# A change to a kernel

A Trainium2 kernel in Tile. Each change is traced through the code before it is run; then its result is given, and at the end why.

## The inputs

From the reference program:

~~~python
D_MODEL = 1024
BATCH = 1
SEQ = 256
DEPTH = 2
N_HEADS = 16
HEAD_DIM = D_MODEL // N_HEADS
D_FF = 4 * D_MODEL
N_A_LAYERS = DEPTH // 2
N_B_LAYERS = DEPTH - N_A_LAYERS
MOBA_BLOCK = 256
MOBA_TOPK = 3
MOBA_Q_CHUNK = 16
FOX_Q_BLOCK = 128
RMS_EPS = 1e-6
NEG_INF = -1e30
DEPTH_2 = 1
EXPAND = 2
D_MIX = EXPAND * D_MODEL
D_SSD = D_MIX // 2
D_MLA = D_MIX - D_SSD
SSD_HEAD_DIM = 64
SSD_HEADS = D_SSD // SSD_HEAD_DIM
SSD_GROUPS = 2
SSD_HPG = SSD_HEADS // SSD_GROUPS
SSD_STATE = 128
CONV_WIDTH = 4
CHUNK = 128
MLA_HEADS = 8
QK_NOPE = 64
QK_ROPE = 32
QK_DIM = QK_NOPE + QK_ROPE
V_HEAD = D_MLA // MLA_HEADS
Q_LORA = 384
KV_LORA = 256
ROPE_THETA = 10000.0
Q_BLOCK = 128
D_FF_2 = 2816
N_MOD = 9
EPS = 1e-6
D_CONV = D_SSD + 2 * SSD_GROUPS * SSD_STATE
IN_WIDTHS = (D_SSD, D_SSD, SSD_GROUPS * SSD_STATE, SSD_GROUPS * SSD_STATE,
             SSD_HEADS, Q_LORA, KV_LORA, QK_ROPE)
D_IN_PROJ = sum(IN_WIDTHS)
IN_SPLITS = tuple(int(v) for v in np.cumsum(IN_WIDTHS)[:-1])
def setup_inputs(seed=0):
    out = dict(first_inputs(seed))
    for name, value in second_inputs(seed + 1).items():
        if name != "x":
            out[name + "_2"] = value
    return out
def setup_inputs(seed=0):
    import zlib
    import numpy as np
    out = dict(_drawn_inputs(seed))
    spreads = {}
    factors = {'attn_norm': 8.0,
     'kv_norm': 8.0,
     'mlp_norm': 3.275,
     'final_norm': 2.708,
     'conv_b_2': 7.442,
     'd_skip_2': 7.442,
     'ssd_norm_w_2': 3.302,
     'q_norm_w_2': 8.0,
     'kv_norm_w_2': 3.142,
     'mla_norm_w_2': 3.257,
     'norm_ffn2_2': 3.438}
    for name, (base, spread) in spreads.items():
        noise = np.random.default_rng([zlib.crc32(name.encode()), seed]).standard_normal(out[name].shape)
        drawn = base * np.exp(spread * noise) if base else spread * noise
        out[name] = __import__('jax').numpy.asarray(drawn.astype(out[name].dtype))
    for name, factor in factors.items():
        out[name] = (out[name] * factor).astype(out[name].dtype)
    return out
~~~

## The kernel

This version passes the check below. Parts that the changes do not touch are left out, as marked.

~~~python
import math
from contextlib import ExitStack
import concourse.bass as bass
import concourse.tile as tile
from concourse import mybir
from concourse._compat import with_exitstack
from concourse.bass_isa import ReduceOp
F32 = mybir.dt.float32
F32R = mybir.dt.float32r
I32 = mybir.dt.int32
AF = mybir.ActivationFunctionType
OP = mybir.AluOpType
AX = mybir.AxisListType
S = 256
D = 1024
H = 16
NEG = -1e30
EPS = 1e-6
TP = 128
F2 = 2816
D_CONV = 1536
INV_FREQ = [10000.0 ** (-i / 16.0) for i in range(16)]
@with_exitstack
def kernel_body(ctx: ExitStack, tc: tile.TileContext, a: dict, out: bass.AP):
    nc = tc.nc
    PE, ACT, DVE, POOL = nc.tensor, nc.scalar, nc.vector, nc.gpsimd
    const = ctx.enter_context(tc.tile_pool(name="const", bufs=1))
    rawp = ctx.enter_context(tc.tile_pool(name="rawp", bufs=5))
    whp = ctx.enter_context(tc.tile_pool(name="whp", bufs=5))
    res = ctx.enter_context(tc.tile_pool(name="res", bufs=1))
    b4 = ctx.enter_context(tc.tile_pool(name="b4", bufs=6))
    s2 = ctx.enter_context(tc.tile_pool(name="s2", bufs=3))
    adap = ctx.enter_context(tc.tile_pool(name="adap", bufs=2))
    tiny = ctx.enter_context(tc.tile_pool(name="tiny", bufs=24))
    dram = ctx.enter_context(tc.tile_pool(name="dram", bufs=1, space=bass.MemoryType.DRAM))
    psa = ctx.enter_context(tc.tile_pool(name="psa", bufs=4, space=bass.MemoryType.PSUM))
    psm = ctx.enter_context(tc.tile_pool(name="psm", bufs=4, space=bass.MemoryType.PSUM))
    def acc_ps(shape=(TP, 512)):
        return psa.tile(list(shape), F32, tag="acc", name="acc")
    def mm_ps(shape=(TP, 512)):
        return psm.tile(list(shape), F32, tag="mm", name="mm")
    def tp_ps(shape=(TP, 4, TP)):
        return psm.tile(list(shape), F32, tag="mm", name="tp")
    BUFS = {"x": 4, "q": 12, "m": 10, "ra": 3, "rb": 4, "pr": 4, "pT": 5, "gm": 2}
    def sb(tag, shape=(TP, 512), dt=F32, name=None):
        return s2.tile(list(shape), dt, tag=tag, name=name or tag, bufs=BUFS[tag])
    def big(shape=(TP, D), name="b"):
        return b4.tile(list(shape), F32, tag="b", name=name)
    def tt(shape, name="t", dt=F32):
        return tiny.tile(list(shape), dt, tag="t", name=name)
    def f(ap):
        return ap.bitcast(F32)
    ident = const.tile([TP, TP], F32)
    POOL.memset(ident, 0.0)
    POOL.affine_select(out=ident, in_=ident, pattern=[[-1, TP]], compare_op=OP.not_equal,
                       fill=1.0, base=0, channel_multiplier=1)
    ones = const.tile([TP, TP], F32)
    POOL.memset(ones, 1.0)
    upper = const.tile([TP, TP], F32)
    POOL.affine_select(out=upper, in_=ones, pattern=[[1, TP]], compare_op=OP.is_ge,
                       fill=0.0, base=0, channel_multiplier=-1)
    after = const.tile([TP, TP], F32)
    POOL.affine_select(out=after, in_=ones, pattern=[[-1, TP]], compare_op=OP.is_gt,
                       fill=0.0, base=0, channel_multiplier=1)
    dist = const.tile([TP, S], F32)
    POOL.iota(dist, pattern=[[-1, S]], base=TP, channel_multiplier=1, allow_small_or_imprecise_dtypes=True)
    POOL.affine_select(out=dist, in_=dist, pattern=[[-1, S]], compare_op=OP.is_ge, fill=1e32,
                       base=TP, channel_multiplier=1)
    mask = const.tile([TP, S], F32)
    POOL.memset(mask, 0.0)
    POOL.affine_select(out=mask, in_=mask, pattern=[[-1, S]], compare_op=OP.is_ge, fill=NEG,
                       base=TP, channel_multiplier=1)
    minus_half = const.tile([TP, 1], F32)
    POOL.memset(minus_half, -0.5)
    h = [res.tile([TP, D], F32, name=f"h{t}") for t in range(2)]
    def columns(n, parts, eng):
        rows = sb("ra", (TP, TP), name="rows")
        r = 0
        for src in parts:
            m = src.shape[0]
            eng.dma_start(rows[r:r + m, :], src)
            r += m
        c = const.tile([TP, n], F32, name=f"cols{n}")
        p = tp_ps((TP, n))
        PE.transpose(p, rows[0:n, :], ident[0:n, 0:n])
        DVE.tensor_copy(c, p)
        return c
    nc.sync.dma_start(h[0], a["x"][0, 0:TP, :])
    cols0 = columns(16, [a["attn_norm"].rearrange("l (k p) -> (l k) p", p=TP)], nc.sync)
    cols1 = columns(24, [a["mlp_norm"].rearrange("l (k p) -> (l k) p", p=TP),
                         a["kv_norm"].rearrange("(k p) -> k p", p=TP)], nc.gpsimd)
    g_attn = [cols0[:, 0:8], cols0[:, 8:16]]
    g_mlp = [cols1[:, 0:8], cols1[:, 8:16]]
    g_kv = cols1[:, 16:24]
    def weights(w, r0, nk, c0, n, gain=None):
        got = []
        step = max(1, 1024 // n)
        for k0 in range(0, nk, step):
            m = min(step, nk - k0)
            raw = rawp.tile([TP, m, n], F32, tag="raw", name="raw")
            r = r0 + k0 * TP
            nc.sync.dma_start(raw, w[r:r + m * TP, c0:c0 + n].rearrange("(k p) f -> p k f", p=TP))
            hi = whp.tile([TP, m, n], F32R, tag="wh", name="wh")
            lo = whp.tile([TP, m, n], F32R, tag="wl", name="wl")
            if gain is None:
                ACT.copy(hi, raw)
                DVE.tensor_tensor(lo, raw, f(hi), op=OP.subtract)
            else:
                for k in range(m):
                    g = gain[:, k0 + k:k0 + k + 1]
                    ACT.mul(hi[:, k], raw[:, k], g)
                    DVE.scalar_tensor_tensor(out=lo[:, k], in0=raw[:, k], scalar=g, in1=f(hi[:, k]),
                                             op0=OP.mult, op1=OP.subtract)
            got += [(hi[:, k], lo[:, k]) for k in range(m)]
        return got
    def pair(tag, shape=(TP, 512)):
        return sb(tag, shape, F32R, tag + "h"), sb(tag, shape, F32R, tag + "l")
    def split(hi, lo, src):
        ACT.copy(hi, src)
        DVE.tensor_tensor(lo, src, f(hi), op=OP.subtract)
    def transposed(blocks, tag):
        got = []
        for i in range(0, len(blocks), 4):
            part = blocks[i:i + 4]
            hi, lo = pair(tag, (TP, len(part), TP))
            transposed_into(hi, lo, part)
            got += [(hi[:, j, :], lo[:, j, :]) for j in range(len(part))]
        return got
    def transposed_into(hi, lo, blocks):
        p = tp_ps((TP, len(blocks), TP))
        for j, b in enumerate(blocks):
            PE.transpose(p[:, j, :], b, ident)
        split(hi, lo, p)
    def new_xT():
        return [pair("x", (TP, 4, S)) for _ in range(2)]
    def by_t(xT, t):
        return [(x[0][:, j, t * TP:(t + 1) * TP], x[1][:, j, t * TP:(t + 1) * TP]) for x in xT for j in range(4)]
    def product_T(ps, xT, chunks):
        for k, (wh, wl) in enumerate(chunks):
            xh, xl = (z[:, k % 4, :] for z in xT[k // 4])
            for i in range(2 * len(ps)):
                c = slice(i * TP, (i + 1) * TP)
                o = ps[i // 2][:, i % 2, :]
                PE.matmul(o, lhsT=wh[:, c], rhs=xh, start=k == 0 and i % 2 == 0, stop=False)
                PE.matmul(o, lhsT=wh[:, c], rhs=xl, start=False, stop=False)
                PE.matmul(o, lhsT=wl[:, c], rhs=xh, start=False, stop=k == len(chunks) - 1 and i % 2 == 1)
    def hidden_part(q):
        hi, lo = pair("m", (TP, 2, S))
        split(hi, lo, q)
        return [(hi[:, j, :], lo[:, j, :]) for j in range(2)]
    def tok(hT, t):
        return [(x[:, t * TP:(t + 1) * TP], y[:, t * TP:(t + 1) * TP]) for x, y in hT]
    def product(p, xT, chunks, first=True, last=True):
        n = len(xT)
        for k in range(n):
            (xh, xl), (wh, wl) = xT[k], chunks[k]
            PE.matmul(p, lhsT=xh, rhs=wh, start=first and k == 0, stop=False)
            PE.matmul(p, lhsT=xh, rhs=wl, start=False, stop=False)
            PE.matmul(p, lhsT=xl, rhs=wh, start=False, stop=last and k == n - 1)
    def by_k(*chunks):
        return [x for c in chunks for x in c]
    def mean_square(parts, n, eps=EPS):
        ss = tt((TP, len(parts)), "ss")
        for i, x in enumerate(parts):
            junk = sb("ra", name="junk")
            ACT.activation(out=junk[:, 0:x.shape[1]], in_=x, func=AF.Square, scale=n ** -0.5,
                           accum_out=ss[:, i:i + 1])
        v = tt((TP, 1), "v")
        if len(parts) == 2:
            DVE.tensor_scalar(v, ss[:, 0:1], ss[:, 1:2], eps, op0=OP.add, op1=OP.add)
        else:
            DVE.tensor_scalar(v, ss, eps, None, op0=OP.add)
        return v
    def rsqrt(v):
        y = tt((TP, 1), "y")
        POOL.tensor_tensor(y, v, minus_half, op=OP.pow)
        return y
    def halves(x):
        return [x[:, 0:512], x[:, 512:1024]]
    def row_bc(src, n, pool_tile):
        nc.sync.dma_start(pool_tile, src.unsqueeze(0).to_broadcast([TP, n]))
        return pool_tile
    def log1p_of(e, n):
        z = tt((TP, n), "z")
        q = tt((TP, n), "q")
        DVE.tensor_scalar(q, e, 2.0, None, op0=OP.add)
        DVE.reciprocal(q, q)
        DVE.tensor_tensor(z, e, q, op=OP.mult)
        DVE.tensor_tensor(q, z, z, op=OP.mult)
        r = tt((TP, n), "r")
        DVE.tensor_scalar(r, q, 1.0 / 19, None, op0=OP.mult)
        for c in (17, 15, 13, 11, 9, 7, 5, 3):
            DVE.scalar_tensor_tensor(out=r, in0=r, scalar=1.0 / c, in1=q, op0=OP.add, op1=OP.mult)
        DVE.scalar_tensor_tensor(out=r, in0=r, scalar=1.0, in1=z, op0=OP.add, op1=OP.mult)
        DVE.tensor_scalar(r, r, 2.0, None, op0=OP.mult)
        return r
    def softmax_part(t, sc, nh, scale, biased):
        nk = (t + 1) * TP
        pr = sb("pr", (TP, nh, nk))
        biased(pr, sc)
        m = tt((TP, nh), "m")
        DVE.tensor_reduce(out=m, in_=pr, axis=AX.X, op=OP.max, negate=True)
# ... lines 203 to 212 left out
        pT = sb("pT", (TP, nh * (t + 1), TP))
# ... lines 214 to 216 left out
        return pT, rs
    def attend(t, qT, kT, v, biased):
        mix = sb("rb", (TP, 8, 64), name="mix")
        nh = 4 if t == 0 else 2
        for g in range(0, 8, 2 * nh):
            scs = [mm_ps((TP, nh, (t + 1) * TP)) for _ in range(2)]
            for i in range(nh):
                blk, b = divmod(g // 2 + i, 2)
                for half in range(2):
                    r = slice(64 * half, 64 * half + 64)
                    PE.matmul(scs[half][:, i, :], lhsT=qT[blk][r, b, t * TP:(t + 1) * TP],
                              rhs=kT[blk][r, b, 0:(t + 1) * TP], start=True, stop=True)
            for half in range(2):
                heads = slice(g + half, g + 2 * nh, 2)
                pT, rs = softmax_part(t, scs[half], nh, *biased(heads))
                o = tp_ps((TP, nh, 64))
                for i in range(nh):
                    hd = g + half + 2 * i
                    for kb in range(t + 1):
                        PE.matmul(o[:, i, :], lhsT=pT[:, i * (t + 1) + kb, :],
                                  rhs=v[kb][:, hd * 64:(hd + 1) * 64], start=kb == 0, stop=kb == t)
                DVE.tensor_tensor(mix[:, heads, :], o, rs.unsqueeze(2).to_broadcast([TP, nh, 64]), op=OP.mult)
        return mix.rearrange("p a b -> p (a b)")
    keep = const
    trp = ctx.enter_context(tc.tile_pool(name="trp", bufs=4))
    cbp = ctx.enter_context(tc.tile_pool(name="cbp", bufs=2))
    ada = {}
    def ada_step(j, kk):
        if kk == 0:
            acc = adap.tile([TP, D], F32, tag="ada", name="ada")
# ... lines 247 to 249 left out
        acc = ada[j]
        raw = rawp.tile([TP, D], F32, tag="raw", name="raw")
        nc.sync.dma_start(raw, a["w_ada_2"][0, kk * TP:(kk + 1) * TP, j * D:(j + 1) * D])
        DVE.scalar_tensor_tensor(out=acc, in0=raw, scalar=c_act[:, kk:kk + 1], in1=acc, op0=OP.mult, op1=OP.add)
        if kk == 7:
# ... lines 255 to 258 left out
            ada[j] = dram.tile([1, D], F32, name=f"mod{j}")
            nc.gpsimd.dma_start(ada[j], row)
    def modulation(i):
        got = []
        for j in range(3 * i, 3 * i + 3):
            m = big(name="mod")
            nc.sync.dma_start(m, ada[j].to_broadcast([TP, D]))
            if j % 3 == 1:
                g = row_bc(norm2[i], D, big(name="gn"))
                DVE.scalar_tensor_tensor(out=m, in0=m, scalar=1.0, in1=g, op0=OP.add, op1=OP.mult)
            got.append(m)
        return got
    norm2 = [a["norm_ffn1_2"][0], a["norm_mix_2"][0], a["norm_ffn2_2"][0]]
    ada_todo = []
    def ada_tick(n=1):
        for _ in range(n):
            if ada_todo:
                ada_step(*ada_todo.pop(0))
    def linear_bias(g, t):
        d = dist if t == 1 else dist[:, TP:S]
        def biased(heads):
            def put(o, x):
                for i, hd in enumerate(range(heads.start, heads.stop, heads.step)):
                    slope = 2.0 ** (-8.0 * (8 * g + hd + 1) / H)
                    DVE.scalar_tensor_tensor(out=o[:, i, :], in0=d, scalar=-8.0 * slope, in1=x[:, i, :],
                                             op0=OP.mult, op1=OP.add)
            return 0.125, put
        return biased
    def forget_logits(b0, b1, g, t):
        def biased(heads):
            if t == 0:
                b = b0[g][:, heads, :]
            else:
                b = b1[2 * g + heads.start // 4][:, heads.start % 4:4:2, :]
            return 1.0, lambda o, x: DVE.scalar_tensor_tensor(out=o, in0=x, scalar=0.125, in1=b,
                                                              op0=OP.mult, op1=OP.add)
        return biased
    def hidden_T(first=False):
        xT, v = new_xT(), []
        for t in range(2):
            if first and t == 1:
                nc.sync.dma_start(h[1], a["x"][0, TP:S, :])
            for i, (hi, lo) in enumerate(xT):
                transposed_into(hi[:, :, t * TP:(t + 1) * TP], lo[:, :, t * TP:(t + 1) * TP],
                                [h[t][:, k * TP:(k + 1) * TP] for k in range(4 * i, 4 * i + 4)])
            v.append(mean_square(halves(h[t]), D))
        return xT, v
    def w_o_part(acc, mixT, w, g):
        chunks = [weights(w, g * 512, 4, s * 512, 512) for s in range(2)]
        order = [(s, t) for s in range(2) for t in range(2)] if g == 0 else \
            [(s, t) for t in range(2) for s in range(2)]
        for s, t in order:
            product(acc[t][s], mixT[t], by_k(chunks[s]), first=g == 0, last=g == 1)
    def down_pipeline(acc, cuts, up, w_down, ticks):
        made = None
        for j in range(len(cuts) + 1):
            new = up(j) if j < len(cuts) else None
            if j > 0:
                c0, n = cuts[j - 1]
                first, last = j == 1, j == len(cuts)
                dn = [weights(w_down, c0, n // TP, s * 512, 512) for s in range(2)]
                order = [(t, s) for t in range(2) for s in range(2)] if last else \
                    [(t, s) for s in range(2) for t in range(2)]
                for t, s in order:
                    if first:
                        acc[t][s] = acc_ps()
                    product(acc[t][s], tok(made, t), dn[s], first=first, last=last)
            made = new
            ada_tick(ticks)
    def mlp(layer):
        xT, v = hidden_T()
        acc = [[None, None], [None, None]]
        r2 = []
# ... lines 332 to 335 left out
        w_up, w_down = a["w_up"][layer], a["w_down"][layer]
        def up(j):
            ch = weights(w_up, 0, 8, j * 512, 512, g_mlp[layer])
            hT = []
            ps = [mm_ps((TP, 2, S)) for _ in range(2)]
            product_T(ps, xT, ch)
            for p in ps:
                q = sb("rb", (TP, 2, S), name="sq")
                r = sb("ra", (TP, 2, S), name="relu")
                ACT.activation(out=r, in_=p, func=AF.Relu)
                DVE.tensor_tensor(q, r, p, op=OP.mult)
                hT += hidden_part(q)
            return hT
        down_pipeline(acc, [(j * 512, 512) for j in range(8)], up, w_down, 3)
        for t in range(2):
            for s in range(2):
                cs = slice(s * 512, (s + 1) * 512)
                DVE.scalar_tensor_tensor(out=h[t][:, cs], in0=acc[t][s], scalar=r2[t], in1=h[t][:, cs],
                                         op0=OP.mult, op1=OP.add)
    def attention_layer(layer, qkv):
        xT, v = hidden_T(layer == 0)
        rstd = [rsqrt(x) for x in v]
        p = tp_ps((TP, S))
        for t in range(2):
            y = sb("ra", (TP, TP), name="rstdb")
            POOL.tensor_copy(y, rstd[t].to_broadcast([TP, TP]))
            PE.transpose(p[:, t * TP:(t + 1) * TP], y, ident)
        rrow = sb("ra", (TP, S), name="rrow")
        ACT.copy(rrow, p)
        bias = forget_bias(xT, rstd) if layer == 1 else None
        mixT = [[], []]
        for g in range(2):
            qk, vv = [[], []], []
            for n, (w, c0, gain) in enumerate(qkv[g]):
                ch = [weights(w, kc * 512, 4, c0, 512, gain[:, kc * 4:kc * 4 + 4]) for kc in range(2)]
                if n == 2:
                    for t in range(2):
                        p = acc_ps()
                        product(p, by_t(xT, t), by_k(*ch))
                        o = sb("q", name="vtok")
                        ACT.mul(o, p, rstd[t])
                        vv.append(o)
                else:
                    ps = [acc_ps((TP, 2, S)) for _ in range(2)]
                    product_T(ps, xT, by_k(*ch))
                    for p in ps:
                        o = sb("q", (TP, 2, S), name="qkv"[n] + "T")
                        DVE.tensor_tensor(o, p, rrow.unsqueeze(1).to_broadcast([TP, 2, S]), op=OP.mult)
                        qk[n].append(o)
                ada_tick(3)
            for t in range(2):
                m = attend(t, *qk, vv, forget_logits(*bias, g, t) if layer == 1 else linear_bias(g, t))
                mixT[g].append(transposed([m[:, k * TP:(k + 1) * TP] for k in range(4)], "m"))
        acc = [[acc_ps() for _ in range(2)] for _ in range(2)]
        for g in range(2):
            w_o_part(acc, mixT[g], a["w_o"][layer], g)
        for t in range(2):
            for s in range(2):
                cs = slice(s * 512, (s + 1) * 512)
                DVE.tensor_tensor(h[t][:, cs], acc[t][s], h[t][:, cs], op=OP.add)
    def forget_bias(xT, rstd):
        raw = rawp.tile([TP, 8, H], F32, tag="raw", name="raw")
        nc.sync.dma_start(raw, a["w_f"].rearrange("(k p) f -> p k f", p=TP))
        hi = whp.tile([TP, 8, H], F32R, tag="wh", name="wh")
        lo = whp.tile([TP, 8, H], F32R, tag="wl", name="wl")
        sc = sb("ra", (TP, 8, H), name="wf")
        DVE.tensor_tensor(sc, raw, g_kv.unsqueeze(2).to_broadcast([TP, 8, H]), op=OP.mult)
        ACT.copy(hi, sc)
        DVE.tensor_tensor(lo, sc, f(hi), op=OP.subtract)
        lf = []
        for t in range(2):
            p = mm_ps((TP, H))
            product(p, by_t(xT, t), [(hi[:, k], lo[:, k]) for k in range(8)])
            y = tt((TP, H), "fy")
            DVE.scalar_tensor_tensor(out=y, in0=p, scalar=rstd[t], in1=bf_bc, op0=OP.mult, op1=OP.add)
            e = tt((TP, H), "fe")
            DVE.scalar_tensor_tensor(out=e, in0=y, scalar=-1.0, in1=y, op0=OP.mult, op1=OP.min)
            ACT.activation(out=e, in_=e, func=AF.Exp)
            l1 = log1p_of(e, H)
            x = tt((TP, H), "lf")
            DVE.scalar_tensor_tensor(out=x, in0=y, scalar=0.0, in1=l1, op0=OP.min, op1=OP.subtract)
            lf.append(x)
        c = []
        cT = sb("ra", (H, S), name="cT")
        cp = tp_ps((H, S))
        for t in range(2):
            p = mm_ps((TP, H))
            PE.matmul(p, lhsT=upper, rhs=lf[t], start=True, stop=t == 0)
            if t == 1:
                PE.matmul(p, lhsT=ones, rhs=lf[0], start=False, stop=True)
            x = tt((TP, H), "c")
            DVE.tensor_copy(x, p)
            c.append(x)
            PE.transpose(cp[:, t * TP:(t + 1) * TP], x, ident)
        DVE.tensor_scalar(cT, cp, -1.0, None, op0=OP.mult)
        cd = dram.tile([H, S], F32, name="cd")
        nc.gpsimd.dma_start(cd, cT)
        b0, b1 = [], []
        for g in range(2):
            x0 = big((TP, 8, TP), "fb0")
            for q in range(2):
                x1 = big((TP, 4, S), "fb1")
                r = 8 * g + 4 * q
                nc.sync.dma_start(x1, cd[r:r + 4, :].unsqueeze(0).to_broadcast([TP, 4, S]))
                for i in range(4):
                    DVE.scalar_tensor_tensor(out=x0[:, 4 * q + i, :], in0=x1[:, i, 0:TP], scalar=c[0][:, r + i:r + i + 1],
                                             in1=mask[:, TP:S], op0=OP.add, op1=OP.add)
                    DVE.scalar_tensor_tensor(out=x1[:, i, :], in0=x1[:, i, :], scalar=c[1][:, r + i:r + i + 1],
                                             in1=mask, op0=OP.add, op1=OP.add)
                b1.append(x1)
            b0.append(x0)
        return b0, b1
    wq = a["moba_w_qkv"][0]
    attention_layer(0, [[(wq, n * D + g * 512, g_attn[0]) for n in range(3)] for g in range(2)])
    bf_bc = const.tile([TP, H], F32)
    row_bc(a["b_f"], H, bf_bc)
    cols2 = columns(89, [a["conv_w_2"][0].rearrange("w (k p) -> (w k) p", p=TP)] +
                    [a[n][0].rearrange("(k p) -> k p", p=TP)
# ... lines 454 to 456 left out
    c_act = const.tile([TP, 8], F32)
    ACT.activation(out=c_act, in_=cols2[:, 81:89], func=AF.Silu)
    dtb_bc = const.tile([TP, H], F32)
    a_bc = const.tile([TP, H], F32)
    ds_bc = const.tile([TP, H], F32)
# ... lines 462 to 464 left out
    pos_i = const.tile([TP, 2], I32)
    nc.sync.dma_start(pos_i, a["positions_2"].rearrange("o (t p) -> p (o t)", p=TP))
    pos = const.tile([TP, 2], F32)
    DVE.tensor_copy(pos, pos_i)
    freq = const.tile([TP, 16], F32)
    for i in range(16):
        POOL.memset(freq[:, i:i + 1], INV_FREQ[i])
    ang = const.tile([TP, 2, 16], F32)
    turns = const.tile([TP, 2, 16], F32)
    sin = const.tile([TP, 2, 16], F32)
    cos = const.tile([TP, 2, 16], F32)
# ... lines 476 to 478 left out
    DVE.tensor_scalar(turns, turns, 12582912.0, None, op0=OP.subtract)
# ... lines 480 to 483 left out
        DVE.scalar_tensor_tensor(out=ang, in0=turns, scalar=-c, in1=ang, op0=OP.mult, op1=OP.add)
    DVE.tensor_scalar(ang, ang, 3.1415925, -3.1415925, op0=OP.min, op1=OP.max)
    ACT.activation(out=sin, in_=ang, func=AF.Sin)
    DVE.scalar_tensor_tensor(out=ang, in0=ang, scalar=-1.0, in1=ang, op0=OP.mult, op1=OP.max)
# ... lines 488 to 494 left out
    mlp(1)
    def cols(s):
        return slice(s * 512, (s + 1) * 512)
    def modulated(xT, t, src, r, shift, gain):
        for s in range(2):
            y = sb("rb", name="hn")
            DVE.scalar_tensor_tensor(out=y, in0=src[s], scalar=r, in1=gain[:, cols(s)], op0=OP.mult, op1=OP.mult)
            DVE.tensor_tensor(y, y, shift[:, cols(s)], op=OP.add)
            hi, lo = xT[s]
            transposed_into(hi[:, :, t * TP:(t + 1) * TP], lo[:, :, t * TP:(t + 1) * TP],
                            [y[:, k * TP:(k + 1) * TP] for k in range(4)])
    def add_gated(acc, t, s, gate, scale=None):
        y = sb("ra", name="gated")
        if scale is None:
            DVE.tensor_tensor(y, acc, gate[:, cols(s)], op=OP.mult)
        else:
            DVE.scalar_tensor_tensor(out=y, in0=acc, scalar=scale, in1=gate[:, cols(s)],
                                     op0=OP.mult, op1=OP.mult)
        DVE.tensor_tensor(h[t][:, cols(s)], h[t][:, cols(s)], y, op=OP.add)
    def ffn(xT, gate, wg, wu, wd):
        acc = [[None, None], [None, None]]
        cuts = [(j * 512, 512) for j in range(5)] + [(2560, 256)]
        def up(j):
            c0, n = cuts[j]
            ch = weights(wg, 0, 8, c0, n)
            sg = []
            ps = [mm_ps((TP, 2, S)) for _ in range(n // S)]
            product_T(ps, xT, ch)
            for i, p in enumerate(ps):
                x = sb("ra", (TP, 2, S), name="sg")
                ACT.activation(out=x, in_=p, func=AF.Silu)
                sg.append(x)
            ch = weights(wu, 0, 8, c0, n)
            hT = []
            ps = [mm_ps((TP, 2, S)) for _ in range(n // S)]
            product_T(ps, xT, ch)
            for i, p in enumerate(ps):
                q = sb("rb", (TP, 2, S), name="gu")
                DVE.tensor_tensor(q, sg[i], p, op=OP.mult)
                hT += hidden_part(q)
            return hT
        down_pipeline(acc, cuts, up, wd, 4)
        for t in range(2):
            for s in range(2):
                add_gated(acc[t][s], t, s, gate)
    shift, gain, gate = modulation(0)
    fin = row_bc(a["final_norm"], D, big(name="fin"))
    xT = new_xT()
    for t in range(2):
        u = []
        for s in range(2):
            y = sb("rb", name="u")
            DVE.tensor_tensor(y, h[t][:, cols(s)], fin[:, cols(s)], op=OP.mult)
            u.append(y)
        r = rsqrt(mean_square(halves(h[t]), D))
        w = mean_square(u, D, 0.0)
        r2 = tt((TP, 1), "r2")
        DVE.tensor_tensor(r2, r, r, op=OP.mult)
        DVE.tensor_scalar(w, w, r2, EPS, op0=OP.mult, op1=OP.add)
        rr = rsqrt(w)
        DVE.tensor_tensor(rr, rr, r, op=OP.mult)
        modulated(xT, t, u, rr, shift, gain)
        for s in range(2):
            DVE.tensor_scalar(h[t][:, cols(s)], u[s], r, None, op0=OP.mult)
    ffn(xT, gate, a["ffn1_w_gate_2"][0], a["ffn1_w_up_2"][0], a["ffn1_w_down_2"][0])
    def normed(shift, gain):
        xT = new_xT()
        for t in range(2):
            modulated(xT, t, halves(h[t]), rsqrt(mean_square(halves(h[t]), D)), shift, gain)
        return xT
    def mixer():
        shift, gain, gate = modulation(1)
        xT = normed(shift, gain)
        w_in = a["w_in_2"][0]
        kern = [[cols2[:, w * 12 + c:w * 12 + c + 1] for c in range(12)] for w in range(4)]
        kbias = [cols2[:, 48 + c:49 + c] for c in range(12)]
        def project(c0, n):
            ch = [weights(w_in, kc * 512, 4, c0, n) for kc in range(2)]
            got = []
            for t in range(2):
                p = acc_ps((TP, n))
                product(p, by_t(xT, t), by_k(*ch))
                got.append(p)
            return got
        dt, dA, cqT, rq = [], [], [], []
        for t, p in enumerate(project(2560, 400)):
            y = tt((TP, H), "dty")
            DVE.tensor_tensor(y, p[:, 0:H], dtb_bc, op=OP.add)
            e = tt((TP, H), "dte")
            DVE.scalar_tensor_tensor(out=e, in0=y, scalar=-1.0, in1=y, op0=OP.mult, op1=OP.min)
            ACT.activation(out=e, in_=e, func=AF.Exp)
            l1 = log1p_of(e, H)
            d = keep.tile([TP, H], F32, name=f"dt{t}")
            DVE.scalar_tensor_tensor(out=d, in0=y, scalar=0.0, in1=l1, op0=OP.max, op1=OP.add)
            x = keep.tile([TP, H], F32, name=f"dA{t}")
# ... lines 590 to 592 left out
            x = sb("ra", (TP, 384), name="cq")
# ... lines 594 to 597 left out
        for t, p in enumerate(project(2960, 288)):
            x = sb("ra", (TP, 288), name="ckv")
# ... lines 600 to 602 left out
            y = keep.tile([TP, 32], F32, name=f"kr{t}")
# ... lines 604 to 611 left out
                x = sb("ra", (TP, 4, 96), name="qtok")
# ... lines 613 to 615 left out
            ktok = [sb("rb", (TP, 4, 96), name="ktok") for _ in range(2)]
# ... lines 617 to 631 left out
        for t in range(2):
# ... lines 633 to 653 left out
            ymT.append(transposed([ym[t][:, k * TP:(k + 1) * TP] for k in range(8)], "q"))
        def conv(c0, n, dsts):
            ch = [weights(w_in, kc * 512, 4, D + c0 * TP, n * TP) for kc in range(2)]
            ps = [acc_ps((TP, 2, S)) for _ in range(n // 2)]
# ... lines 658 to 668 left out
                th = sb("ra", (TP, 2, S), name="th")
# ... lines 670 to 672 left out
        cT = sb("m", (TP, 2, S), name="cT")
# ... lines 674 to 676 left out
            xf = [sb("rb", (TP, 2, S), name="xf") for _ in range(2)]
# ... lines 678 to 690 left out
        PE.matmul(p, lhsT=after, rhs=dA[0], start=True, stop=True)
        decay = keep.tile([TP, H], F32, name="decay")
        ACT.activation(out=decay, in_=p, func=AF.Exp)
        p = mm_ps((TP, H))
        PE.matmul(p, lhsT=upper, rhs=dA[1], start=True, stop=True)
        ea = keep.tile([TP, H], F32, name="ea")
        ACT.activation(out=ea, in_=p, func=AF.Exp)
        yT = [[], []]
        for g in range(2):
# ... lines 700 to 702 left out
            bt = cbp.tile([TP, TP], F32, tag="cb", name="bt")
            ACT.copy(bt, p)
            xd = sb("rb", name="xdd")
# ... lines 706 to 709 left out
            prev = sb("rb", name="prev")
            ACT.copy(prev, p)
            for t in range(2):
# ... lines 713 to 715 left out
                cb = cbp.tile([TP, TP], F32, tag="cb", name="cb")
# ... lines 717 to 721 left out
                    yo = sb("ra", (TP, 8, 64), name="yo")
# ... lines 723 to 727 left out
                    m = sb("gm", (TP, 4, TP))
# ... lines 729 to 743 left out
            th = sb("ra", name="th")
# ... lines 745 to 750 left out
        w_out = a["w_out_2"][0]
        def out_part(r0, xT, gain, scale):
            acc = [[acc_ps() for _ in range(2)] for _ in range(2)]
            for g in range(2):
                ch = [weights(w_out, r0 + g * 512, 4, s * 512, 512, gain[:, 4 * g:4 * g + 4]) for s in range(2)]
                order = [(s, t) for s in range(2) for t in range(2)] if g == 0 else \
                    [(s, t) for t in range(2) for s in range(2)]
                for s, t in order:
                    product(acc[t][s], xT[t][4 * g:4 * g + 4], by_k(ch[s]), first=g == 0, last=g == 1)
                ada_tick(6)
            for t in range(2):
                for s in range(2):
                    add_gated(acc[t][s], t, s, gate, None if scale is None else scale[t])
        out_part(D, ymT, cols2[:, 73:81], rm)
        out_part(0, yT, cols2[:, 65:73], None)
    def head_T(x, name):
        p = tp_ps()
        for i in range(4):
            PE.transpose(p[0:96, i, :], x[:, i, :], ident)
        o = sb("q", (TP, 4, TP), name=name)
        ACT.copy(o[0:96], p[0:96])
        return o
    def rope(dst, src, t, n):
        c, s = (x[:, t, :].unsqueeze(1).to_broadcast([TP, n, 16]) for x in (cos, sin))
        u1, u2 = src[:, :, 0:16], src[:, :, 16:32]
        m = [trp.tile([TP, n, 16], F32, tag="tr", name="tr") for _ in range(4)]
        for o, u, w in ((m[0], u1, c), (m[1], u2, s), (m[2], u2, c), (m[3], u1, s)):
            DVE.tensor_tensor(o, u, w, op=OP.mult)
        DVE.tensor_tensor(dst[:, :, 0:16], m[0], m[1], op=OP.subtract)
        DVE.tensor_tensor(dst[:, :, 16:32], m[2], m[3], op=OP.add)
    mixer()
    shift, gain, gate = modulation(2)
    ffn(normed(shift, gain), gate, a["ffn2_w_gate_2"][0], a["ffn2_w_up_2"][0], a["ffn2_w_down_2"][0])
    fin = row_bc(a["norm_final_2"], D, big(name="fin"))
# ... lines 785 to 787 left out
            y = sb("rb", name="y")
# ... lines 789 to 791 left out
_INS = ['x', 'attn_norm', 'moba_w_qkv', 'fox_w_q', 'w_o', 'kv_norm', 'w_kv', 'w_f', 'b_f', 'mlp_norm',
# ... lines 793 to 797 left out
_OUTS = [((1, 256, 1024), 'float32')]
def kernel(**inputs):
# ... lines 800 to 806 left out
    for name in _INS:
        a = _np.ascontiguousarray(inputs[name])
        arrays[f"in_{name}_dram"] = a
        args[name] = nc.dram_tensor(f"in_{name}_dram", a.shape, _mybir.dt.from_np(a.dtype), kind="ExternalInput").ap()
    outs = []
    for i, (shape, dtype) in enumerate(_OUTS):
        dt = _mybir.dt.from_np(_np.dtype(dtype))
        outs.append(nc.dram_tensor(f"out_{i}_dram", shape, dt, kind="ExternalOutput").ap())
# ... lines 815 to 817 left out
    got = tuple(r.results[0][f"out_{i}_dram"] for i in range(len(_OUTS)))
    return got[0]
~~~

## The check

Each version is built for the chip and then run in the instruction-level simulator with its race detector on. The run must end, and the outputs must be finite and agree with the reference within bounds. A version can fail by a data race, a semaphore race, a deadlock, NaN or inf, wrong values, a read of memory that it has not written, or a refusal by the build. The simulator fills memory that was never written with NaN and refuses most reads of bytes that still belong to an earlier tile. Tile gives a tile its slot at its first write; tiles of one tag take their slots in the order in which the code first writes them, while other ready work may be reordered; a deadlock over slots is found when the kernel is built.

## Change 1, to the kernel above

~~~diff
--- before.py
+++ after.py
@@ -35,13 +35,14 @@
     dram = ctx.enter_context(tc.tile_pool(name="dram", bufs=1, space=bass.MemoryType.DRAM))
     psa = ctx.enter_context(tc.tile_pool(name="psa", bufs=4, space=bass.MemoryType.PSUM))
     psm = ctx.enter_context(tc.tile_pool(name="psm", bufs=4, space=bass.MemoryType.PSUM))
+    urgent = tc.high_priority
     def acc_ps(shape=(TP, 512)):
         return psa.tile(list(shape), F32, tag="acc", name="acc")
     def mm_ps(shape=(TP, 512)):
         return psm.tile(list(shape), F32, tag="mm", name="mm")
     def tp_ps(shape=(TP, 4, TP)):
         return psm.tile(list(shape), F32, tag="mm", name="tp")
-    BUFS = {"x": 4, "q": 12, "m": 10, "ra": 3, "rb": 4, "pr": 4, "pT": 5, "gm": 2}
+    BUFS = {"x": 2, "q": 12, "m": 10, "ra": 3, "rb": 4, "pr": 4, "pT": 5, "gm": 2}
     def sb(tag, shape=(TP, 512), dt=F32, name=None):
         return s2.tile(list(shape), dt, tag=tag, name=name or tag, bufs=BUFS[tag])
     def big(shape=(TP, D), name="b"):
@@ -85,7 +86,8 @@
         PE.transpose(p, rows[0:n, :], ident[0:n, 0:n])
         DVE.tensor_copy(c, p)
         return c
-    nc.sync.dma_start(h[0], a["x"][0, 0:TP, :])
+    for t in range(2):
+        nc.sync.dma_start(h[t], a["x"][0, t * TP:(t + 1) * TP, :])
     cols0 = columns(16, [a["attn_norm"].rearrange("l (k p) -> (l k) p", p=TP)], nc.sync)
     cols1 = columns(24, [a["mlp_norm"].rearrange("l (k p) -> (l k) p", p=TP),
                          a["kv_norm"].rearrange("(k p) -> k p", p=TP)], nc.gpsimd)
@@ -180,16 +182,16 @@
     def row_bc(src, n, pool_tile):
         nc.sync.dma_start(pool_tile, src.unsqueeze(0).to_broadcast([TP, n]))
         return pool_tile
-    def log1p_of(e, n):
-        z = tt((TP, n), "z")
-        q = tt((TP, n), "q")
+    def log1p_of(e, shape):
+        z = tt(shape, "z")
+        q = tt(shape, "q")
         DVE.tensor_scalar(q, e, 2.0, None, op0=OP.add)
         DVE.reciprocal(q, q)
         DVE.tensor_tensor(z, e, q, op=OP.mult)
         DVE.tensor_tensor(q, z, z, op=OP.mult)
-        r = tt((TP, n), "r")
-        DVE.tensor_scalar(r, q, 1.0 / 19, None, op0=OP.mult)
-        for c in (17, 15, 13, 11, 9, 7, 5, 3):
+        r = tt(shape, "r")
+        DVE.tensor_scalar(r, q, 1.0 / 17, None, op0=OP.mult)
+        for c in (15, 13, 11, 9, 7, 5, 3):
             DVE.scalar_tensor_tensor(out=r, in0=r, scalar=1.0 / c, in1=q, op0=OP.add, op1=OP.mult)
         DVE.scalar_tensor_tensor(out=r, in0=r, scalar=1.0, in1=z, op0=OP.add, op1=OP.mult)
         DVE.tensor_scalar(r, r, 2.0, None, op0=OP.mult)
@@ -293,15 +295,14 @@
             return 1.0, lambda o, x: DVE.scalar_tensor_tensor(out=o, in0=x, scalar=0.125, in1=b,
                                                               op0=OP.mult, op1=OP.add)
         return biased
-    def hidden_T(first=False):
+    def hidden_T():
         xT, v = new_xT(), []
-        for t in range(2):
-            if first and t == 1:
-                nc.sync.dma_start(h[1], a["x"][0, TP:S, :])
-            for i, (hi, lo) in enumerate(xT):
-                transposed_into(hi[:, :, t * TP:(t + 1) * TP], lo[:, :, t * TP:(t + 1) * TP],
-                                [h[t][:, k * TP:(k + 1) * TP] for k in range(4 * i, 4 * i + 4)])
-            v.append(mean_square(halves(h[t]), D))
+        with urgent():
+            for t in range(2):
+                for i, (hi, lo) in enumerate(xT):
+                    transposed_into(hi[:, :, t * TP:(t + 1) * TP], lo[:, :, t * TP:(t + 1) * TP],
+                                    [h[t][:, k * TP:(k + 1) * TP] for k in range(4 * i, 4 * i + 4)])
+                v.append(mean_square(halves(h[t]), D))
         return xT, v
     def w_o_part(acc, mixT, w, g):
         chunks = [weights(w, g * 512, 4, s * 512, 512) for s in range(2)]
@@ -347,106 +348,127 @@
                 hT += hidden_part(q)
             return hT
         down_pipeline(acc, [(j * 512, 512) for j in range(8)], up, w_down, 3)
-        for t in range(2):
-            for s in range(2):
-                cs = slice(s * 512, (s + 1) * 512)
-                DVE.scalar_tensor_tensor(out=h[t][:, cs], in0=acc[t][s], scalar=r2[t], in1=h[t][:, cs],
-                                         op0=OP.mult, op1=OP.add)
+        with urgent():
+            for t in range(2):
+                for s in range(2):
+                    cs = slice(s * 512, (s + 1) * 512)
+                    DVE.scalar_tensor_tensor(out=h[t][:, cs], in0=acc[t][s], scalar=r2[t], in1=h[t][:, cs],
+                                             op0=OP.mult, op1=OP.add)
     def attention_layer(layer, qkv):
-        xT, v = hidden_T(layer == 0)
-        rstd = [rsqrt(x) for x in v]
-        p = tp_ps((TP, S))
-        for t in range(2):
-            y = sb("ra", (TP, TP), name="rstdb")
-            POOL.tensor_copy(y, rstd[t].to_broadcast([TP, TP]))
-            PE.transpose(p[:, t * TP:(t + 1) * TP], y, ident)
-        rrow = sb("ra", (TP, S), name="rrow")
-        ACT.copy(rrow, p)
+        xT, v = hidden_T()
+        with urgent():
+            rstd = [rsqrt(x) for x in v]
+            p = tp_ps((TP, S))
+            for t in range(2):
+                y = sb("ra", (TP, TP), name="rstdb")
+                POOL.tensor_copy(y, rstd[t].to_broadcast([TP, TP]))
+                PE.transpose(p[:, t * TP:(t + 1) * TP], y, ident)
+            rrow = sb("ra", (TP, S), name="rrow")
+            ACT.copy(rrow, p)
+        def slab(n, g):
+            w, c0, gain = qkv[g][n]
+            ch = by_k(*[weights(w, kc * 512, 4, c0, 512, gain[:, kc * 4:kc * 4 + 4]) for kc in range(2)])
+            got = []
+            if n == 2:
+                for t in range(2):
+                    p = acc_ps()
+                    product(p, by_t(xT, t), ch)
+                    o = sb("q", name="vtok")
+                    ACT.mul(o, p, rstd[t])
+                    got.append(o)
+            else:
+                ps = [acc_ps((TP, 2, S)) for _ in range(2)]
+                product_T(ps, xT, ch)
+                for p in ps:
+                    o = sb("q", (TP, 2, S), name="qkv"[n] + "T")
+                    DVE.tensor_tensor(o, p, rrow.unsqueeze(1).to_broadcast([TP, 2, S]), op=OP.mult)
+                    got.append(o)
+            return got
+        mixT = [[], []]
+        def mixed(g, q, k, v):
+            with urgent():
+                for t in range(2):
+                    m = attend(t, q, k, v, forget_logits(*bias, g, t) if layer == 1 else linear_bias(g, t))
+                    mixT[g].append(transposed([m[:, k * TP:(k + 1) * TP] for k in range(4)], "m"))
+        v0 = slab(2, 0)
         bias = forget_bias(xT, rstd) if layer == 1 else None
-        mixT = [[], []]
-        for g in range(2):
-            qk, vv = [[], []], []
-            for n, (w, c0, gain) in enumerate(qkv[g]):
-                ch = [weights(w, kc * 512, 4, c0, 512, gain[:, kc * 4:kc * 4 + 4]) for kc in range(2)]
-                if n == 2:
-                    for t in range(2):
-                        p = acc_ps()
-                        product(p, by_t(xT, t), by_k(*ch))
-                        o = sb("q", name="vtok")
-                        ACT.mul(o, p, rstd[t])
-                        vv.append(o)
-                else:
-                    ps = [acc_ps((TP, 2, S)) for _ in range(2)]
-                    product_T(ps, xT, by_k(*ch))
-                    for p in ps:
-                        o = sb("q", (TP, 2, S), name="qkv"[n] + "T")
-                        DVE.tensor_tensor(o, p, rrow.unsqueeze(1).to_broadcast([TP, 2, S]), op=OP.mult)
-                        qk[n].append(o)
-                ada_tick(3)
-            for t in range(2):
-                m = attend(t, *qk, vv, forget_logits(*bias, g, t) if layer == 1 else linear_bias(g, t))
-                mixT[g].append(transposed([m[:, k * TP:(k + 1) * TP] for k in range(4)], "m"))
+        q0, k0 = slab(0, 0), slab(1, 0)
+        mixed(0, q0, k0, v0)
+        q1, k1, v1 = slab(0, 1), slab(1, 1), slab(2, 1)
+        mixed(1, q1, k1, v1)
         acc = [[acc_ps() for _ in range(2)] for _ in range(2)]
         for g in range(2):
             w_o_part(acc, mixT[g], a["w_o"][layer], g)
-        for t in range(2):
-            for s in range(2):
-                cs = slice(s * 512, (s + 1) * 512)
-                DVE.tensor_tensor(h[t][:, cs], acc[t][s], h[t][:, cs], op=OP.add)
+        with urgent():
+            for t in range(2):
+                for s in range(2):
+                    cs = slice(s * 512, (s + 1) * 512)
+                    DVE.tensor_tensor(h[t][:, cs], acc[t][s], h[t][:, cs], op=OP.add)
+    def forget_weights():
+        raw = const.tile([TP, 8, H], F32, name="wf")
+        nc.gpsimd.dma_start(raw, a["w_f"].rearrange("(k p) f -> p k f", p=TP))
+        hi = const.tile([TP, 8, H], F32R, name="wfh")
+        lo = const.tile([TP, 8, H], F32R, name="wfl")
+        POOL.tensor_tensor(raw, raw, g_kv.unsqueeze(2).to_broadcast([TP, 8, H]), op=OP.mult)
+        POOL.tensor_copy(hi, raw)
+        POOL.tensor_tensor(lo, raw, f(hi), op=OP.subtract)
+        return hi, lo
     def forget_bias(xT, rstd):
-        raw = rawp.tile([TP, 8, H], F32, tag="raw", name="raw")
-        nc.sync.dma_start(raw, a["w_f"].rearrange("(k p) f -> p k f", p=TP))
-        hi = whp.tile([TP, 8, H], F32R, tag="wh", name="wh")
-        lo = whp.tile([TP, 8, H], F32R, tag="wl", name="wl")
-        sc = sb("ra", (TP, 8, H), name="wf")
-        DVE.tensor_tensor(sc, raw, g_kv.unsqueeze(2).to_broadcast([TP, 8, H]), op=OP.mult)
-        ACT.copy(hi, sc)
-        DVE.tensor_tensor(lo, sc, f(hi), op=OP.subtract)
-        lf = []
-        for t in range(2):
-            p = mm_ps((TP, H))
-            product(p, by_t(xT, t), [(hi[:, k], lo[:, k]) for k in range(8)])
-            y = tt((TP, H), "fy")
-            DVE.scalar_tensor_tensor(out=y, in0=p, scalar=rstd[t], in1=bf_bc, op0=OP.mult, op1=OP.add)
-            e = tt((TP, H), "fe")
+        with urgent():
+            p = mm_ps((H, S))
+            for k in range(8):
+                xh, xl = (z[:, k % 4, :] for z in xT[k // 4])
+                PE.matmul(p, lhsT=wf[0][:, k], rhs=xh, start=k == 0, stop=False)
+                PE.matmul(p, lhsT=wf[0][:, k], rhs=xl, start=False, stop=False)
+                PE.matmul(p, lhsT=wf[1][:, k], rhs=xh, start=False, stop=k == 7)
+            fT = sb("ra", (H, S), name="fT")
+            ACT.copy(fT, p)
+            p = mm_ps((TP, 2, H))
+            y = tt((TP, 2, H), "fy")
+            for t in range(2):
+                PE.transpose(p[:, t, :], fT[:, t * TP:(t + 1) * TP], ident[0:H, 0:H])
+            for t in range(2):
+                DVE.scalar_tensor_tensor(out=y[:, t, :], in0=p[:, t, :], scalar=rstd[t], in1=bf_bc,
+                                         op0=OP.mult, op1=OP.add)
+            e = tt((TP, 2, H), "fe")
             DVE.scalar_tensor_tensor(out=e, in0=y, scalar=-1.0, in1=y, op0=OP.mult, op1=OP.min)
             ACT.activation(out=e, in_=e, func=AF.Exp)
-            l1 = log1p_of(e, H)
-            x = tt((TP, H), "lf")
-            DVE.scalar_tensor_tensor(out=x, in0=y, scalar=0.0, in1=l1, op0=OP.min, op1=OP.subtract)
-            lf.append(x)
-        c = []
-        cT = sb("ra", (H, S), name="cT")
-        cp = tp_ps((H, S))
-        for t in range(2):
-            p = mm_ps((TP, H))
-            PE.matmul(p, lhsT=upper, rhs=lf[t], start=True, stop=t == 0)
-            if t == 1:
-                PE.matmul(p, lhsT=ones, rhs=lf[0], start=False, stop=True)
-            x = tt((TP, H), "c")
-            DVE.tensor_copy(x, p)
-            c.append(x)
-            PE.transpose(cp[:, t * TP:(t + 1) * TP], x, ident)
-        DVE.tensor_scalar(cT, cp, -1.0, None, op0=OP.mult)
-        cd = dram.tile([H, S], F32, name="cd")
-        nc.gpsimd.dma_start(cd, cT)
-        b0, b1 = [], []
-        for g in range(2):
-            x0 = big((TP, 8, TP), "fb0")
-            for q in range(2):
-                x1 = big((TP, 4, S), "fb1")
-                r = 8 * g + 4 * q
-                nc.sync.dma_start(x1, cd[r:r + 4, :].unsqueeze(0).to_broadcast([TP, 4, S]))
-                for i in range(4):
-                    DVE.scalar_tensor_tensor(out=x0[:, 4 * q + i, :], in0=x1[:, i, 0:TP], scalar=c[0][:, r + i:r + i + 1],
-                                             in1=mask[:, TP:S], op0=OP.add, op1=OP.add)
-                    DVE.scalar_tensor_tensor(out=x1[:, i, :], in0=x1[:, i, :], scalar=c[1][:, r + i:r + i + 1],
-                                             in1=mask, op0=OP.add, op1=OP.add)
-                b1.append(x1)
-            b0.append(x0)
+            l1 = log1p_of(e, (TP, 2, H))
+            lf = tt((TP, 2, H), "lf")
+            DVE.scalar_tensor_tensor(out=lf, in0=y, scalar=0.0, in1=l1, op0=OP.min, op1=OP.subtract)
+            p = mm_ps((TP, 2, H))
+            for t in range(2):
+                PE.matmul(p[:, t, :], lhsT=upper, rhs=lf[:, t, :], start=True, stop=t == 0)
+                if t == 1:
+                    PE.matmul(p[:, t, :], lhsT=ones, rhs=lf[:, 0, :], start=False, stop=True)
+            c = tt((TP, 2, H), "c")
+            DVE.tensor_copy(c, p)
+            p = mm_ps((H, S))
+            for t in range(2):
+                PE.transpose(p[:, t * TP:(t + 1) * TP], c[:, t, :], ident)
+            cT = sb("ra", (H, S), name="cT")
+            ACT.mul(cT, p, -1.0)
+            cd = dram.tile([H, S], F32, name="cd")
+            nc.gpsimd.dma_start(cd, cT)
+            b0, b1 = [], []
+            for g in range(2):
+                x0 = big((TP, 8, TP), "fb0")
+                for q in range(2):
+                    x1 = big((TP, 4, S), "fb1")
+                    r = 8 * g + 4 * q
+                    nc.gpsimd.dma_start(x1, cd[r:r + 4, :].unsqueeze(0).to_broadcast([TP, 4, S]))
+                    for i in range(4):
+                        DVE.scalar_tensor_tensor(out=x0[:, 4 * q + i, :], in0=x1[:, i, 0:TP],
+                                                 scalar=c[:, 0, r + i:r + i + 1], in1=mask[:, TP:S],
+                                                 op0=OP.add, op1=OP.add)
+                        DVE.scalar_tensor_tensor(out=x1[:, i, :], in0=x1[:, i, :], scalar=c[:, 1, r + i:r + i + 1],
+                                                 in1=mask, op0=OP.add, op1=OP.add)
+                    b1.append(x1)
+                b0.append(x0)
         return b0, b1
     wq = a["moba_w_qkv"][0]
     attention_layer(0, [[(wq, n * D + g * 512, g_attn[0]) for n in range(3)] for g in range(2)])
+    wf = forget_weights()
     bf_bc = const.tile([TP, H], F32)
     row_bc(a["b_f"], H, bf_bc)
     cols2 = columns(89, [a["conv_w_2"][0].rearrange("w (k p) -> (w k) p", p=TP)] +
@@ -505,12 +527,13 @@
                             [y[:, k * TP:(k + 1) * TP] for k in range(4)])
     def add_gated(acc, t, s, gate, scale=None):
         y = sb("ra", name="gated")
-        if scale is None:
-            DVE.tensor_tensor(y, acc, gate[:, cols(s)], op=OP.mult)
-        else:
-            DVE.scalar_tensor_tensor(out=y, in0=acc, scalar=scale, in1=gate[:, cols(s)],
-                                     op0=OP.mult, op1=OP.mult)
-        DVE.tensor_tensor(h[t][:, cols(s)], h[t][:, cols(s)], y, op=OP.add)
+        with urgent():
+            if scale is None:
+                DVE.tensor_tensor(y, acc, gate[:, cols(s)], op=OP.mult)
+            else:
+                DVE.scalar_tensor_tensor(out=y, in0=acc, scalar=scale, in1=gate[:, cols(s)],
+                                         op0=OP.mult, op1=OP.mult)
+            DVE.tensor_tensor(h[t][:, cols(s)], h[t][:, cols(s)], y, op=OP.add)
     def ffn(xT, gate, wg, wu, wd):
         acc = [[None, None], [None, None]]
         cuts = [(j * 512, 512) for j in range(5)] + [(2560, 256)]
@@ -533,34 +556,36 @@
                 DVE.tensor_tensor(q, sg[i], p, op=OP.mult)
                 hT += hidden_part(q)
             return hT
-        down_pipeline(acc, cuts, up, wd, 4)
+        down_pipeline(acc, cuts, up, wd, 6)
         for t in range(2):
             for s in range(2):
                 add_gated(acc[t][s], t, s, gate)
     shift, gain, gate = modulation(0)
     fin = row_bc(a["final_norm"], D, big(name="fin"))
     xT = new_xT()
-    for t in range(2):
-        u = []
-        for s in range(2):
-            y = sb("rb", name="u")
-            DVE.tensor_tensor(y, h[t][:, cols(s)], fin[:, cols(s)], op=OP.mult)
-            u.append(y)
-        r = rsqrt(mean_square(halves(h[t]), D))
-        w = mean_square(u, D, 0.0)
-        r2 = tt((TP, 1), "r2")
-        DVE.tensor_tensor(r2, r, r, op=OP.mult)
-        DVE.tensor_scalar(w, w, r2, EPS, op0=OP.mult, op1=OP.add)
-        rr = rsqrt(w)
-        DVE.tensor_tensor(rr, rr, r, op=OP.mult)
-        modulated(xT, t, u, rr, shift, gain)
-        for s in range(2):
-            DVE.tensor_scalar(h[t][:, cols(s)], u[s], r, None, op0=OP.mult)
+    with urgent():
+        for t in range(2):
+            u = []
+            for s in range(2):
+                y = sb("rb", name="u")
+                DVE.tensor_tensor(y, h[t][:, cols(s)], fin[:, cols(s)], op=OP.mult)
+                u.append(y)
+            r = rsqrt(mean_square(halves(h[t]), D))
+            w = mean_square(u, D, 0.0)
+            r2 = tt((TP, 1), "r2")
+            DVE.tensor_tensor(r2, r, r, op=OP.mult)
+            DVE.tensor_scalar(w, w, r2, EPS, op0=OP.mult, op1=OP.add)
+            rr = rsqrt(w)
+            DVE.tensor_tensor(rr, rr, r, op=OP.mult)
+            modulated(xT, t, u, rr, shift, gain)
+            for s in range(2):
+                DVE.tensor_scalar(h[t][:, cols(s)], u[s], r, None, op0=OP.mult)
     ffn(xT, gate, a["ffn1_w_gate_2"][0], a["ffn1_w_up_2"][0], a["ffn1_w_down_2"][0])
     def normed(shift, gain):
         xT = new_xT()
         for t in range(2):
-            modulated(xT, t, halves(h[t]), rsqrt(mean_square(halves(h[t]), D)), shift, gain)
+            with urgent():
+                modulated(xT, t, halves(h[t]), rsqrt(mean_square(halves(h[t]), D)), shift, gain)
         return xT
     def mixer():
         shift, gain, gate = modulation(1)
@@ -583,7 +608,7 @@
             e = tt((TP, H), "dte")
             DVE.scalar_tensor_tensor(out=e, in0=y, scalar=-1.0, in1=y, op0=OP.mult, op1=OP.min)
             ACT.activation(out=e, in_=e, func=AF.Exp)
-            l1 = log1p_of(e, H)
+            l1 = log1p_of(e, (TP, H))
             d = keep.tile([TP, H], F32, name=f"dt{t}")
             DVE.scalar_tensor_tensor(out=d, in0=y, scalar=0.0, in1=l1, op0=OP.max, op1=OP.add)
             x = keep.tile([TP, H], F32, name=f"dA{t}")
~~~

### Trace

1. Hunks in order.
 - `urgent = tc.high_priority` is bound, and `BUFS["x"]` goes from 4 to 2 (pool `s2`, tag "x").
 - Both halves of `h` are loaded up front.
 - `log1p_of` takes a shape and its series loses one term.
 - `hidden_T` loses `first` and runs under `urgent()`.
 - The `mlp` residual add runs under `urgent()`.
 - `attention_layer` becomes `slab` and `mixed`: v0, then the bias, then q0, k0, the first mix, q1, k1, v1 and the second mix. `ada_tick(3)` goes.
 - `forget_weights` is new: const tiles `wf`, `wfh`, `wfl`, computed on POOL.
 - `forget_bias` works on [16, 256] and [128, 2, 16] shapes, tags "mm", "t", "ra", "b".
 - `add_gated`, the final-norm block and `normed` run under `urgent()`; the ffn ticks go from 4 to 6.
 - The mixer's call becomes `log1p_of(e, (TP, H))`.

2. Tag "x": how many tiles does one `new_xT` make? The code is `return [pair("x", (TP, 4, S)) for _ in range(2)]`, and `pair` is `return sb(tag, shape, F32R, tag + "h"), sb(tag, shape, F32R, tag + "l")`. The fourth argument of `sb` is only the name; the tag is "x" in both calls. So there are 2 pairs x 2 = 4 tiles of one tag: xh0, xl0, xh1, xl1. `sb` passes `bufs=BUFS[tag]`, which overrides the pool's `bufs=3`. Slots: 2 now, 4 before.

3. The first trip by hand is `hidden_T()` from `attention_layer(0, ...)`.
 - t=0, i=0: `transposed_into` transposes four 128x128 blocks of h[0] into one "mm" bank, then `split` does `ACT.copy(hi, src)` and `DVE.tensor_tensor(lo, src, f(hi), ...)`. First write of xh0 takes slot 0; first write of xl0 takes slot 1. Both slots are taken.
 - t=0, i=1: `ACT.copy(hi, src)` is the first write of xh1. It needs a slot of tag "x", so xh0 or xl0 must be released.
 - t=1, i=0: columns 128:256 of xh0 and xl0 are written. These writes are accessors of xh0 and xl0.

4. Can xh0 be released before xh1 is written? A release depends on all accessors of the tile. The accessors of xh0 include the t=1 write and, in `slab(2, 0)`, `product(p, by_t(xT, t), ch)`. `by_t` runs `for x in xT for j in range(4)`, so for t=0 its eight chunks are four from pair 0, then four from pair 1, accumulated into one `p`. For t=1 the matmuls read pair 0 again, at columns 128:256.

5. Could the pair-0 reads all be issued before pair 1 is needed? Within t=0, k=0..3 read only pair 0 and could go ahead. But `slab(0, 0)`, `slab(1, 0)` and the three slabs of g=1 also read pair 0 through `product_T`: `xT[k // 4]` is pair 0 for k=0..3.
 The q slab's accumulators need four acc tiles' worth of progress: v takes two "acc" tiles, q two, k two, and tag "acc" has 4 slots. The k slab's two accumulators need two of those four slots released, v's or q's; a release follows `ACT.mul(o, p, rstd[t])` for v and the `DVE.tensor_tensor` that reads `p` for q, and either needs its accumulation to finish over k=4..7, which reads xh1 and xl1. So the k slab's reads of pair 0 depend on pair 1 being written. Pair 1 waits for pair 0's release, and that release waits for the k slab's reads. The cycle is closed whatever reordering is allowed.

6. Does the PE stream give another closure? `product` is also written in order onto one accumulator, and `mixed(0, ...)` must consume q and k before the g=1 slabs finish; their pair-0 reads lie later still. Nothing in the diff turns the four tiles into two: the shape stays (TP, 4, S) and the `range(2)` in `new_xT` is untouched. No schedule has both pairs resident. The failure is over slots, so it is found when the kernel is built.

7. Remaining places: the load of `h`. `nc.sync.dma_start(h[t], a["x"][0, t * TP:(t + 1) * TP, :])` for t=0 and 1 writes rows 0:128 and 128:256, before the transposes read them. h[1] still has a writer.

8. Is `bias` bound when `mixed` reads it? `mixed` is defined before the line `bias = forget_bias(xT, rstd) if layer == 1 else None`, but it is first called after it. In layer 1, `wf` comes from `wf = forget_weights()`, which is called after layer 0; `bf_bc` is filled by `row_bc` before layer 1, as before.

9. `forget_weights`: 8 x 16 x 4 = 512 bytes per partition for each of three const tiles. POOL reads and writes SBUF only, with no PSUM operand. `wf` is written by the DMA, scaled by `g_kv`, then `hi` and `lo` are written before any matmul reads them.

10. `forget_bias` PSUM regions.
 - `mm_ps((H, S))` is 1 KiB per partition. lhsT [128, 16] and rhs [128, 256] give [16, 256]; only k=0 has start.
 - `mm_ps((TP, 2, H))` takes two transposes from fT [16, 128] with ident[0:16, 0:16]; the output [128, 16] fits.
 - For the cumulative sum, t=0 starts and stops in columns 0:16. t=1 then starts in columns 16:32, which clears the bank's bits, but the Trainium skill's page on PSUM says that clears bits, not data, and the t=0 group receives no later matmul. `ones` then adds lf[:, 0] onto t=1 only, so the sum is intact.

11. `log1p_of`: z = e/(e+2) with e in (0, 1], so z is at most 1/3. The dropped 1/19 term is relative (1/9)^9/19, about 1.4e-10. Numerically negligible.

12. Tags "t" and "b": `forget_bias` now makes 7 "t" tiles (fy, fe, z, q, r, lf, c) against 14 before. "b" takes 2 + 4 = 6 tiles for 6 slots, unchanged. The tick changes feed `ada_step`, whose lines are partly left out; the printed part does not decide anything before layer 0 meets its slots.

13. Weighing: steps 7 to 12 leave no fault. Steps 2 to 6 give four tiles of tag "x" that must be live together in two slots, already in layer 0, on every schedule. The forecast is a slot deadlock found by the build, before any simulated value exists.

Verdict before the run: it deadlocks (chance of passing: 2 in 100).

### Result

The version deadlocked.

~~~text
DeadlockException: Deadlock detected!
Tile xh_135 (needed by I-149, InstTensorCopy from kernel.py::121) is waiting for a slot of tag 'x' of pool 's2' (bufs=2); all of that tag's slots are held by xh_133, xl_134.
Tile ada_2857 (needed by I-2858, InstMemset from kernel.py::249) is waiting for a slot of tag 'ada' (without tag= or offset=, a tile's tag is its name) of pool 'adap' (bufs=2); all of that tag's slots are held by ada_1703, ada_2173.
Tile acc_444 (needed by I-446, InstMatmult from kernel.py::146) is waiting for a slot of tag 'acc' (without tag= or offset=, a tile's tag is its name) of pool 'psa' (bufs=4); all of that tag's slots are held by acc_224, acc_251, acc_310, acc_311.
Tile wh_422 (needed by I-424, InstActivation from kernel.py::113) is waiting for a slot of tag 'wh' (without tag= or offset=, a tile's tag is its name) of pool 'whp' (bufs=5); all of that tag's slots are held by wh_210, wh_218, wh_296, wh_304, wh_414.
Tile raw_756 (needed by I-757, InstDMACopy from kernel.py::104) is waiting for a slot of tag 'raw' (without tag= or offset=, a tile's tag is its name) of pool 'rawp' (bufs=5); all of that tag's slots are held by raw_420, raw_428, raw_436, raw_740, raw_748.
If the tiles on a line above must be live at the same time, raise bufs= for their tag or give some of them another tag.
  line 840, in kernel: with _tile.TileContext(nc) as tc:
~~~

## Trying a fix

Steps 2 to 5 found it: xh_133 and xl_134, pair 0, hold both slots of tag 'x' (bufs=2) while xh_135, first of pair 1, waits. The other lines queue behind. Four slots are required; one "pr" slot is given up to make room in SBUF.

~~~diff
--- before.py
+++ after.py
@@ -43,5 +43,5 @@
     def tp_ps(shape=(TP, 4, TP)):
         return psm.tile(list(shape), F32, tag="mm", name="tp")
-    BUFS = {"x": 2, "q": 12, "m": 10, "ra": 3, "rb": 4, "pr": 4, "pT": 5, "gm": 2}
+    BUFS = {"x": 4, "q": 12, "m": 10, "ra": 3, "rb": 4, "pr": 3, "pT": 5, "gm": 2}
     def sb(tag, shape=(TP, 512), dt=F32, name=None):
         return s2.tile(list(shape), dt, tag=tag, name=name or tag, bufs=BUFS[tag])
~~~

Four slots hold both pairs. The printed tiles, with "x" at 4 and "pr" at 4, come to roughly 208.6 KiB per partition, because the change adds 1.5 KiB of weights and doubles the "t" slots; about 208 KiB is usable. Three "pr" slots save 2 KiB, and pr likely dies inside softmax_part. Left-out tiles and a hidden second slot cycle remain the risk. Chance of passing: 82 in 100.

The patched version passed the check.

The run confirms that four "x" slots end the stall; the patched version was not run on a chip. The patch cures the fault by taking back the cut of "x"; it keeps the rest of the change and gives up one "pr" slot. No run tested the changed kernel with "x" and "pr" both at 4, so the 208.6 KiB count, and with it the need to give up that slot, is unproven. That "pr" dies inside `softmax_part` was a guess at left-out lines. No second place to mend shows.

## Why change 1 failed

The rule that decides is that a slot stays held until every accessor of its tile is done, and later slabs still read pair 0 through `xT[k // 4]`. The message and the code show it. Before the change, `"x": 4` gave each of the four tiles of one `new_xT` its own slot, so no first write had to wait for a release within its own matrix.

On a chip. The build stops while the instructions are being ordered, so no program exists and nothing reaches a chip.

The trace in hindsight. Right, and by the real cause. Step 2 decided it, with steps 3 to 5 following it to the tile the message names.

Three claims of the trace are false. The first, in step 5, is "The q slab's accumulators need four acc tiles' worth of progress". v's two and q's two just fill the four slots, so q waits for no release; the k slab's first accumulator, the fifth, does. Step 5 also has all three slabs of g=1 read pair 0 through `product_T`, but `slab(2, 1)` reads it through `product` and `by_t`. Step 6 says that `mixed(0, ...)` must consume q and k before the g=1 slabs finish; tag "q" has 12 slots for the 12 tiles of both groups, so nothing in the printed code forces that. The conclusion stands.

The recounted numbers hold: 7 "t" tiles against 14, 6 "b" tiles, 512 bytes, and about 1.4e-10 for the dropped term. The failing build does not test steps 7 to 12; the patched version keeps `log1p_of`, `forget_bias`, `forget_weights` and the early loads, and passes. Step 9 counts the bytes of the new const tiles but does not set them against the SBUF total, which may matter once "x" is back at 4. Step 12 left `ada_step` open.

To carry over. When a change lowers the `bufs` of a tag, count the tiles that one helper call creates under that tag, ignoring their differing names. Then check whether a consumer needs all of them before the first can be released.
